# A change to a kernel

A Trainium2 kernel in Tile. Each change is traced through the code before it is run; then its result is given, and at the end why.

## The inputs

From the reference program:

~~~python
D_MODEL = 1024
BATCH = 1
SEQ = 1024
DEPTH = 1
DEC_BATCH = 1
DEC_SEQ = 64
PAST_LEN = 256
CHUNK = 64
SB_HEADS = 16
SB_HEAD_DIM = 64
SB_WIDTH = SB_HEADS * SB_HEAD_DIM
CONV_CH = D_MODEL
CONV_WIDTH = 31
MEM_TOKENS = 256
MEM_HEADS = 4
MEM_HEAD_DIM = D_MODEL // MEM_HEADS
MEM_WIDTH = MEM_HEADS * MEM_HEAD_DIM
N_BRANCH = 3
FFN_DIM = 2816
FFN_CONV_WIDTH = 3
Q_BLOCK = 128
NORM_EPS = 1e-6
IN_WIDTH = 3 * SB_WIDTH + 2 * CONV_CH + MEM_WIDTH + N_BRANCH * D_MODEL
kernel_name = 'stickbreak_conformer_memory_streaming_encoder'
_drawn_inputs = setup_inputs
def setup_inputs(seed: int = 0) -> dict:
    key = jax.random.key(seed)
    ks = iter(jax.random.split(key, 40))
    def nrm(shape, scale=1.0):
        return jax.random.normal(next(ks), shape, jnp.float32) * scale
    def gain(shape):
        return 1.0 + nrm(shape, 0.02)
    L = DEPTH
    return {
        'x_prompt': nrm((BATCH, SEQ, D_MODEL)),
        'x_sample': nrm((DEC_BATCH, DEC_SEQ, D_MODEL)),
        'mem_prompt': nrm((BATCH, MEM_TOKENS, D_MODEL)),
        'cache_sb_k': nrm((L, DEC_BATCH, SB_HEADS, PAST_LEN, SB_HEAD_DIM)),
        'cache_sb_v': nrm((L, DEC_BATCH, SB_HEADS, PAST_LEN, SB_HEAD_DIM)),
        'state_conv': nrm((L, DEC_BATCH, CONV_WIDTH - 1, CONV_CH), 0.5),
        'state_ffn_conv': nrm((L, DEC_BATCH, FFN_CONV_WIDTH - 1, 2 * FFN_DIM)),
        'cache_mem_k': nrm((L, DEC_BATCH, MEM_HEADS, MEM_TOKENS, MEM_HEAD_DIM)),
        'cache_mem_v': nrm((L, DEC_BATCH, MEM_HEADS, MEM_TOKENS, MEM_HEAD_DIM)),
        'g_mem': gain((L, D_MODEL)),
        'w_mem_kv': nrm((L, D_MODEL, 2 * MEM_WIDTH), D_MODEL ** -0.5),
        'g_mix_pre': gain((L, D_MODEL)),
        'g_mix_post': gain((L, D_MODEL)),
        'w_in': nrm((L, D_MODEL, IN_WIDTH), D_MODEL ** -0.5),
        'w_sb_o': nrm((L, SB_WIDTH, D_MODEL), SB_WIDTH ** -0.5),
        'conv_dw_w': nrm((L, CONV_WIDTH, CONV_CH), CONV_WIDTH ** -0.5),
        'conv_dw_b': nrm((L, CONV_CH), 0.02),
        'conv_ln_g': gain((L, CONV_CH)),
        'conv_ln_b': nrm((L, CONV_CH), 0.02),
        'w_conv_o': nrm((L, CONV_CH, D_MODEL), CONV_CH ** -0.5),
        'w_mem_o': nrm((L, MEM_WIDTH, D_MODEL), MEM_WIDTH ** -0.5),
        'w_out': nrm((L, D_MODEL, D_MODEL), D_MODEL ** -0.5),
        'g_ffn_pre': gain((L, D_MODEL)),
        'g_ffn_post': gain((L, D_MODEL)),
        'w_ffn_up': nrm((L, D_MODEL, 2 * FFN_DIM), D_MODEL ** -0.5),
        'ffn_dw_w': nrm((L, FFN_CONV_WIDTH, 2 * FFN_DIM), FFN_CONV_WIDTH ** -0.5),
        'w_ffn_down': nrm((L, FFN_DIM, D_MODEL), FFN_DIM ** -0.5),
    }
def setup_inputs(seed=0):
    import zlib
    import numpy as np
    out = dict(_drawn_inputs(seed))
    spreads = {}
    factors = {'g_mem': 8.071,
     'g_mix_post': 3.441,
     'conv_ln_g': 4.233,
     'conv_ln_b': 5.188,
     'g_ffn_pre': 2.871,
     'g_ffn_post': 17.99,
     'cache_sb_k': 3.071}
    for name, (base, spread) in spreads.items():
        noise = np.random.default_rng([zlib.crc32(name.encode()), seed]).standard_normal(out[name].shape)
        drawn = base * np.exp(spread * noise) if base else spread * noise
        out[name] = __import__('jax').numpy.asarray(drawn.astype(out[name].dtype))
    for name, factor in factors.items():
        out[name] = (out[name] * factor).astype(out[name].dtype)
    return out
~~~

## The kernel

This version passes the check below. Parts that the changes do not touch are left out, as marked.

~~~python
from contextlib import ExitStack
import concourse.bass as bass
import concourse.tile as tile
from concourse import mybir
from concourse.masks import make_identity, make_upper_triangular
from concourse._compat import with_exitstack
F32 = mybir.dt.float32
F32R = mybir.dt.float32r
BF16 = mybir.dt.bfloat16
AF = mybir.ActivationFunctionType
ALU = mybir.AluOpType
AX = mybir.AxisListType
PSUM = bass.MemoryType.PSUM
DRAM = bass.MemoryType.DRAM
P = 128
D = 1024
NK = D // P
TP = 1024
TS = 64
T = TP + TS
# ... lines 21 to 27 left out
NO = TP + 2 + TS
HW = 4 * 274
CH = ((0, 364), (364, 362), (726, 362))
# ... lines 31 to 44 left out
def encoder_step(ctx: ExitStack, tc: tile.TileContext, I, O):
    nc = tc.nc
    ACT, DVE, POOL, PE, SP = nc.scalar, nc.vector, nc.gpsimd, nc.tensor, nc.sync
    cp = ctx.enter_context(tc.tile_pool(name="cp", bufs=1))
    held = ctx.enter_context(ExitStack())
    wp = held.enter_context(tc.tile_pool(name="wp", bufs=2, reuse_waits="tile"))
    hp = held.enter_context(tc.tile_pool(name="hp", bufs=NK, reuse_waits="tile"))
    banks = ctx.enter_context(ExitStack())
    pp = banks.enter_context(tc.tile_pool(name="pp", bufs=2, space=PSUM))
    dp = ctx.enter_context(tc.tile_pool(name="dp", bufs=1, space=DRAM))
    def bank(tag, name):
        return pp.tile([P, 512], F32, tag=tag, name=name, bufs={"mm": 3, "av": 1}.get(tag, 2))
# ... lines 57 to 64 left out
    mean = cp.tile([P, P], F32, name="mean")
    POOL.memset(mean, 1.0 / D)
# ... lines 67 to 81 left out
    def split(hi, lo, src):
        ACT.copy(out=hi, in_=src)
        DVE.tensor_tensor(out=lo, in0=src, in1=hi.bitcast(F32), op=ALU.subtract)
    def split_scaled(hi, lo, src, col):
        ACT.activation(hi, src, AF.Copy, scale=col)
        DVE.scalar_tensor_tensor(
            out=lo, in0=src, scalar=col, in1=hi.bitcast(F32), op0=ALU.mult, op1=ALU.subtract
# ... lines 89 to 91 left out
    units = [(nm, i) for i in range(NK) for nm in ("cb", "ca", "qm", "ga", "gb")] + [("gc", i) for i in range(NK)]
    base = {"cb": CB, "ca": CA, "qm": CM, "ga": GA, "gb": GB, "gc": GC}
# ... lines 94 to 104 left out
            r = wp.tile([P, NK, P], F32, tag="wraw", name=f"wraw{i}", bufs=3)
# ... lines 106 to 114 left out
            hi = wp.tile([P, NK, P], F32R, tag="whi", name=f"whi{i}")
# ... lines 116 to 118 left out
    def next_w(ahead=2):
# ... lines 120 to 127 left out
        raws.pop(i, None)
        return ready.pop(i)
# ... lines 130 to 135 left out
    def dense_steps(r, chunks, evac, name, kouter=False, ahead=2, tags=("mm",) * 3, lag=0):
        w = next_w(ahead)
        if kouter:
            ps = [bank(tags[i], f"{name}_{i}") for i in range(len(chunks))]
            order = [(k + lag * (ci == 2), ci, k) for k in range(NK) for ci in range(len(chunks))]
            for _, ci, k in sorted(order):
                t0, n = chunks[ci]
                mms(ps[ci][:, :n], w, r, k, (slice(None), slice(t0, t0 + n)), k == 0, k == NK - 1)
                if k == NK - 1:
                    evac(ps[ci][:, :n], t0, n)
                yield k == NK - 1
            return
        for ci, (t0, n) in enumerate(chunks):
            ps = bank(tags[ci], f"{name}_{ci}")
            for k in range(NK):
                mms(ps[:, :n], w, r, k, (slice(None), slice(t0, t0 + n)), k == 0, k == NK - 1)
                if k == NK - 1:
                    evac(ps[:, :n], t0, n)
                yield k == NK - 1
    def dense(*args, **kw):
        for end in dense_steps(*args, **kw):
            if end:
                yield
    def run(g):
        for _ in g:
            pass
    def act_rows(name):
        hi = [hp.tile([P, HW], F32R, tag="ah", name=f"{name}h{k}")[:, :T] for k in range(NK)]
        lo = [hp.tile([P, HW], F32R, tag="al", name=f"{name}l{k}")[:, :T] for k in range(NK)]
        return hi, lo
    def rstd_of(ms, n, pool, name, tag="rstd", bufs=4):
        r = pool.tile([P, 1], F32, tag=tag, name=name, bufs=bufs)
        POOL.tensor_scalar(out=r[:n], in0=ms[:n], scalar1=EPS, scalar2=None, op0=ALU.add)
        POOL.tensor_tensor(out=r[:n], in0=r[:n], in1=mhalf[:n], op=ALU.pow)
        return r
    def segs(t0, n, gap):
        out = []
        if t0 < TP:
            m = min(n, TP - t0)
            out.append((0, m, t0))
        if t0 + n > TP:
            s = max(t0, TP)
            out.append((s - t0, t0 + n - s, s + gap))
        return out
    def layer_norm(t, tile_of):
# ... lines 181 to 190 stand in the diff
        PE.matmul(mu[:, :n], mean, s[:, :n], start=True, stop=True)
# ... lines 192 to 198 stand in the diff
        PE.matmul(var[:n, 0:1], s[:, :n], mean[:, 0:1], start=True, stop=True)
# ... lines 200 to 206 stand in the diff
        yield
        rs = bank("z", f"lrs{t}")
        PE.matmul(rs[:, :n], mean[:n, :], dg[:n, :n], start=True, stop=True)
# ... lines 210 to 217 stand in the diff
    with ExitStack() as st:
        ep = st.enter_context(tc.tile_pool(name="ep", bufs=1, reuse_waits="tile"))
        cw = ep.tile([P, 248], F32, name="cw")
        cst = ep.tile([P, NK * 30], F32, name="cst")
        grow = ep.tile([NK, P], F32, tag="cs", name="grow", bufs=2)
        SP.dma_start(out=grow, in_=I["g_mem"][0].rearrange("(r c) -> r c", c=P))
        def token_tile(src, n, name, tag):
            xt = ep.tile([P, D], F32, tag=tag, name=name, bufs={"qm": 4, "sg": 1}.get(tag, 2))
            SP.dma_start(out=xt[:n], in_=src)
            return xt
        def rstd_raw(xt, n, name, tag="rstd", bufs=4):
            junk = ep.tile([P, D], BF16, tag="junk", name=f"junk_{name}", bufs=1)
            ms = ep.tile([P, 1], F32, tag="ms", name=f"ms_{name}", bufs=4)
            ACT.activation(junk[:n], xt[:n], AF.Square, scale=1.0 / 32.0, accum_out=ms[:n])
            return rstd_of(ms, n, ep, f"rstd_{name}", tag, bufs)
        def norm(xt, n, name):
            r = rstd_raw(xt, n, name)
            DVE.tensor_scalar_mul(xt[:n], xt[:n], r[:n, 0:1])
        def turn(tiles, hi, lo, t0, gcol, name):
            n = sum(m for _, m in tiles)
            def piece(k):
                ps = bank("z" if k % 2 else "tr", f"{name}_{k}")
                o = 0
                for xt, m in tiles:
                    PE.transpose(ps[:, o : o + m], xt[:m, k * P : (k + 1) * P], ident[:m, :m])
                    o += m
                split_scaled(hi(k)[:, t0 : t0 + n], lo(k)[:, t0 : t0 + n], ps[:, :n], gcol[:, k : k + 1])
            return [lambda k=k: piece(k) for k in range(NK)]
        def x_tile(t):
            src = I["x_prompt"][0][t * P : (t + 1) * P, :] if t < 8 else I["x_sample"][0]
            return token_tile(src, rows_of(t), f"x{t}", XTAG[t])
        def vec_in(rows, n, c):
            ps = bank("tr", f"vecT{c}")
            PE.transpose(ps[:, :n], rows, ident[:n, :n])
            (DVE.tensor_copy if c == 0 else ACT.copy)(out=vec[:, c : c + n], in_=ps[:, :n])
        XTAG = ("qm",) * 4 + ("gt", "gt", "u", "u", "sg")
        hT = act_rows("h")
# ... lines 255 to 262 left out
        def vec_rows():
            rows = ep.tile([40, P], F32, tag="cs", name="vrows", bufs=2)
# ... lines 265 to 267 left out
        def x_group(ts):
            return [lambda t=t: norm(xts[t], rows_of(t), f"x{t}") for t in ts] + turn(
                [(xts[t], rows_of(t)) for t in ts], lambda k: hT[0][k], lambda k: hT[1][k], ts[0] * P, g_pre_c, f"xT{ts[0]}"
            )
        def small_inputs():
            r31 = ep.tile([124, 2, P], F32, tag="kf", name="r31", bufs=2)
            SP.dma_start(out=r31, in_=I["conv_dw_w"][0].rearrange("t (k c) -> (t k) c", c=P).rearrange("(a r) c -> r a c", r=124))
            r3 = ep.tile([66, 2, P], F32, tag="kf", name="r3", bufs=2)
            SP.dma_start(out=r3, in_=I["ffn_dw_w"][0].rearrange("t (k c) -> (t k) c", c=P).rearrange("(a r) c -> r a c", r=66))
            rst = ep.tile([30, D], F32, tag="acc", name="rst", bufs=2)
            SP.dma_start(out=rst, in_=I["state_conv"][0, 0])
            rfs = ep.tile([88, P], F32, tag="cs", name="rfs", bufs=2)
# ... lines 280 to 300 left out
        with tc.manual_schedule(engines={mybir.EngineType.Activation}):
# ... lines 302 to 306 left out
        def mem_kv(kv):
            acc = [bank(tag, f"mkv{kv}_{i}") for i, tag in enumerate(("mm", "mm", "mm", "av"))]
            for k in range(NK):
                wh, wl = (w.rearrange("p k c -> p (k c)") for w in next_w())
                for i, ps in enumerate(acc):
# ... lines 312 to 316 left out
                if k < NK - 1:
                    yield
            stage = []
            for a in range(2):
                st = ep.tile([P, D], F32, tag="ost", name=f"mst{kv}{a}", bufs=2)
                ACT.activation(st[:, 0:512], acc[2 * a], AF.Copy, scale=rmem[a][:, 0:1])
                DVE.tensor_scalar_mul(st[:, 512:D], acc[2 * a + 1], rmem[a][:, 0:1])
# ... lines 324 to 329 left out
            yield
# ... lines 331 to 346 left out
        def drain(n):
            owed[0] += n
            while owed[0] >= 1 and bg:
                bg.pop(0)()
                owed[0] -= 1
            owed[0] = min(owed[0], 1.0)
        def conv_ops(i, u):
            acc = ep.tile([P, 1118], F32, tag="acc", name=f"acc{i}", bufs=2)
            def first():
                ACT.activation(acc, u[:, 0:1118], AF.Identity, bias=cb_c[:, i : i + 1], scale=cw[:, i : i + 1])
            def tap(t):
                DVE.scalar_tensor_tensor(
                    out=acc, in0=u[:, t : t + 1118], scalar=cw[:, t * 8 + i : t * 8 + i + 1], in1=acc,
                    op0=ALU.mult, op1=ALU.add,
                )
            def last():
                SP.dma_start(out=d_cc[i * P : (i + 1) * P, 0:TP], in_=acc[:, 0:TP])
                SP.dma_start(out=d_cc[i * P : (i + 1) * P, TP:T], in_=acc[:, 1054:1118])
            return [first] + [lambda t=t: tap(t) for t in range(1, 31)] + [last]
        def conv_state(i, u):
            tp = bank("tr", f"cs{i}")
            PE.transpose(tp[:30, 0:P], u[:, 1024:1054], ident)
            PE.transpose(tp[:30, P : 2 * P], u[:, 1118:1148], ident)
            cs = ep.tile([30, 2 * P], F32, tag="cs", name=f"cso{i}", bufs=2)
            ACT.copy(out=cs, in_=tp[:30, : 2 * P])
            SP.dma_start(out=O["conv_state_prompt"][0, 0][:, i * P : (i + 1) * P], in_=cs[:, 0:P])
            SP.dma_start(out=O["conv_state_sample"][0, 0][:, i * P : (i + 1) * P], in_=cs[:, P : 2 * P])
        def mem_attention(h, qh, ql):
            ost = [ep.tile([P, T], F32, tag="ost", name=f"ost{h}{j}", bufs=2) for j in range(2)]
            kr = ep.tile([P, 2, 256], F32, tag="mst", name=f"ckr{h}", bufs=2)
# ... lines 377 to 379 left out
            ckh = ep.tile([P, 2, 256], F32R, tag="ck", name=f"ckh{h}", bufs=2)
            ckl = ep.tile([P, 2, 256], F32R, tag="ck", name=f"ckl{h}", bufs=2)
# ... lines 382 to 386 left out
            yield
# ... lines 388 to 394 left out
            def softmax(sc, n, m, pt, name):
                mx = ep.tile([P, 2], F32, tag="mx", name=f"mx{name}", bufs=4)
                sm = ep.tile([P, 2], F32, tag="sm", name=f"sm{name}", bufs=4)
                DVE.tensor_reduce(
                    out=mx[:n, :m], in_=sc[:n, : 256 * m].rearrange("p (a b) -> p a b", b=256), op=ALU.max, axis=AX.X
                )
                DVE.tensor_scalar_mul(mx[:n, :m], mx[:n, :m], -1.0 / 16.0)
                for a in range(m):
                    ACT.activation(
                        pt[:n, a, :], sc[:n, a * 256 : (a + 1) * 256], AF.Exp, bias=mx[:n, a : a + 1],
                        scale=1.0 / 16.0, accum_out=sm[:n, a : a + 1],
                    )
                DVE.reciprocal(sm[:n, :m], sm[:n, :m])
                for a in range(m):
                    DVE.tensor_scalar_mul(pt[:n, a, :], pt[:n, a, :], sm[:n, a : a + 1])
            for g in range(2):
                pt = ep.tile([P, 4, 256], F32, tag="b", name=f"mp{h}{g}", bufs=4)
                for b in range(2):
                    sc = bank("z", f"msc{h}{g}{b}")
                    for a in range(2):
                        scores(sc[:, a * 256 : (a + 1) * 256], 4 * g + 2 * b + a, mkh[h], mkl[h])
                    softmax(sc, P, 2, pt[:, 2 * b : 2 * b + 2, :], f"{h}{g}{b}")
                    yield
                yield
                ph = ep.tile([P, 2, 512], F32R, tag="b", name=f"mph{h}{g}", bufs=4)
                pl = ep.tile([P, 2, 512], F32R, tag="b", name=f"mpl{h}{g}", bufs=4)
                for a in range(2):
                    tp = bank("tr", f"mpT{h}{g}{a}")
                    for t in range(4):
                        PE.transpose(tp[:, t * P : (t + 1) * P], pt[:, t, a * P : (a + 1) * P], ident)
                    split(ph[:, a, :], pl[:, a, :], tp)
                yield
                for j in range(2):
                    o = bank("z", f"mo{h}{g}{j}")
                    c = slice(h * 256 + j * P, h * 256 + (j + 1) * P)
                    for a in range(2):
                        PE.matmul(o, mvh[a][:, c], ph[:, a, :], start=a == 0, stop=False)
                        PE.matmul(o, mvh[a][:, c], pl[:, a, :], start=False, stop=False)
                        PE.matmul(o, mvl[a][:, c], ph[:, a, :], start=False, stop=a == 1)
                    ACT.copy(out=ost[j][:, g * 512 : (g + 1) * 512], in_=o)
                yield
            sc = bank("z", f"msc{h}s")
# ... lines 437 to 447 stand in the diff
                    PE.matmul(
                        o[:, j * TS : (j + 1) * TS], vr[:, a, j * P : (j + 1) * P], pf[:, a * TS : (a + 1) * TS],
                        start=a == 0, stop=a == 1,
                    )
            for j in range(2):
                ACT.copy(out=ost[j][:, TP:T], in_=o[:, j * TS : (j + 1) * TS])
                SP.dma_start(out=d_om[(2 * h + j) * P : (2 * h + j + 1) * P, :], in_=ost[j])
            yield
        mem_gens = []
        def step_mem(n=1):
            for _ in range(n):
                while mem_gens:
                    try:
                        next(mem_gens[0])
# ... lines 462 to 473 stand in the diff
        def conv_b(i):
            sg = ep.tile([P, T], F32, tag="sg", name=f"sg{i}", bufs=1)
            u = ep.tile([P, 1148], F32, tag="u", name=f"u{i}", bufs=2)
            us[i] = (sg, u)
            def evac(ps, t0, n):
                ACT.activation(sg[:, t0 : t0 + n], ps, AF.Sigmoid)
            yield from dense(hT, CH, evac, f"cb{i}")
        def conv_a(i):
            sg, u = us[i]
            def evac(ps, t0, n):
                for o, m, c in segs(t0, n, 60):
                    c0 = c + 30 if c < TP else c
                    DVE.tensor_tensor(
                        out=u[:, c0 : c0 + m], in0=ps[:, o : o + m], in1=sg[:, t0 + o : t0 + o + m], op=ALU.mult
                    )
            yield from dense(hT, CH, evac, f"ca{i}")
        def start_conv(i):
            drain(len(bg))
            _, u = us.pop(i)
            POOL.memset(u[:, 0:30], 0.0)
            POOL.tensor_copy(out=u[:, 1054:1084], in_=cst[:, i * 30 : (i + 1) * 30])
            bg.extend(conv_ops(i, u))
            conv_state(i, u)
        def mem_q(i):
            qmh[i] = ep.tile([P, T], F32R, tag="qm", name=f"qmh{i}", bufs=4)
            qml[i] = ep.tile([P, T], F32R, tag="qm", name=f"qml{i}", bufs=4)
            def evac(ps, t0, n):
                split(qmh[i][:, t0 : t0 + n], qml[i][:, t0 : t0 + n], ps)
            yield from dense(hT, CH, evac, f"qm{i}")
        def pace(g, ops):
            for _ in g:
                drain(ops)
                step_mem()
        todo = [None] * 3
        vrows = []
        slab = 0
        for kv in range(2):
            for _ in mem_kv(kv):
                slab += 1
                if slab == 6:
                    rmem += [rstd_raw(mt[i], P, f"mem{i}", "rmem", 2) for i in range(2)]
                if slab < NT:
                    xts.append(x_tile(slab))
                if slab == 1:
                    vrows.append(vec_rows())
                if slab == 2:
                    vec_in(vrows[0], 40, NK)
                if slab in (4, 8, 9):
                    todo += x_group({4: (0, 1, 2, 3), 8: (4, 5, 6, 7), 9: (8,)}[slab])
                if slab == 8:
                    todo += [lambda h=h: key_turn(h) for h in range(4)]
                if slab == 10:
                    todo.append(small_inputs)
                for _ in range(4):
                    if todo and (f := todo.pop(0)):
                        f()
# ... lines 530 to 540 stand in the diff
            elif nm == "ca":
                pace(conv_a(i), 2.2)
                start_conv(i)
            elif nm == "qm":
                pace(mem_q(i), 2.2)
# ... lines 546 to 565 stand in the diff
            step_mem()
        while live:
            g = live.pop(0)
            if next(g, 0) is None:
# ... lines 570 to 577 stand in the diff
        kept = []
        def project(p, S):
            waiting = []
            def free():
                return p < 2 or all(u.over for u in weave.units[p - 2])
            def keep_q():
                if "qd" not in S:
                    for nm in ("qd", "ql"):
                        S[nm] = [ap.tile([P, T], F32R, tag=nm, name=f"{nm}{p}{i}", bufs=4) for i in range(2)]
                for ps, t0, n in waiting:
                    c = slice(t0, t0 + n)
                    split(S["qd"][0][:, c], S["ql"][0][:, c], ps)
                    weave.work((n, n))
                waiting.clear()
            for end in dense_steps(hT, QCH, lambda *a: waiting.append(a), f"q{p}"):
                if waiting and free():
                    keep_q()
                yield end
            if waiting:
                weave.until(free)
                keep_q()
            for q in (S["qd"], S["ql"]):
                for d, s, e in ((1, 64, 64), (1, 0, 64), (0, 64, 0)):
                    SP.dma_start(out=q[d][s : s + 64, :].bitcast(F32), in_=q[0][e : e + 64, :].bitcast(F32))
            vpast = ap.tile([P, 2, P], F32, tag="vpr", name=f"vpr{p}", bufs=2)
            def load_past(dst, src):
                for i in range(2):
                    SP.dma_start(
                        out=dst[:, :, 64 * i : 64 * i + 64], in_=src[0, 0, 2 * p + i].rearrange("(a p) d -> p a d", p=P)
                    )
            load_past(vpast, I["cache_sb_v"])
            S["vpast"] = vpast
            def token_major(ps, t0, n, nm, out_p, out_s, after=None, guard=None):
                weave.until(lambda: len(kept) < 2)
                kept.append((nm, t0))
                f = ap.tile([P, 384], F32, tag="kvf", name=f"{nm}f{p}_{t0}", bufs=2)
                ACT.copy(out=f[:, :n], in_=ps)
                done = weave.work((n, 0))
                def turn():
                    kept.remove((nm, t0))
                    tp = bank("tr", f"{nm}T{p}_{t0}")
# ... lines 619 to 624 left out
                    sg = ap.tile([P, 384], F32, tag="kvs", name=f"{nm}s{p}_{t0}", bufs=2)
                    ACT.copy(out=sg[:, : m * P], in_=tp[:, : m * P])
                    if after:
                        after(tp, m)
                    for i in range(2):
                        SP.dma_start(
                            out=out_p[0, 0, 2 * p + i, t0 : t0 + m * P].rearrange("(a p) d -> p a d", p=P),
                            in_=sg[:, : m * P].rearrange("p (a c) -> p a c", c=P)[:, :, 64 * i : 64 * i + 64],
                        )
                    if rest:
                        sn = sg[P - rest :, m * P : m * P + P]
                        ACT.copy(out=sn, in_=tp[P - rest :, m * P : m * P + P])
                        if nm == "v":
                            DVE.tensor_copy(out=S["vn"][P - rest :, :], in_=sn)
                        for i in range(2):
                            SP.dma_start(out=out_s[0, 0, 2 * p + i], in_=sn[:, 64 * i : 64 * i + 64])
                weave.late(turn, done, n, after is not None, guard)
# ... lines 642 to 646 left out
            def k_split(dst, ps, c):
                n = c.stop - c.start
                hi = ap.tile([P, 384], F32R, tag="kh", name=f"kh{p}_{n}_{c.start}", bufs=2)
# ... lines 650 to 663 left out
            yield from dense_steps(hT, QCH, evac_k, f"k{p}")
# ... lines 665 to 679 left out
            yield from dense_steps(hT, QCH, evac_v, f"v{p}", kouter=p == NK - 1, lag=3)
        def stick(rows, groups, n, be, r):
            for zt, c0, m in groups:
                ACT.activation(be[:rows, c0 : c0 + m], zt[:rows, :m], AF.Sigmoid, scale=0.125)
                ACT.activation(r[:rows, c0 : c0 + m], zt[:rows, :m], AF.Sigmoid, scale=-0.125)
        def sticks(rows, n, be, r):
            rv = r[:rows, 0:n][:, ::-1]
            DVE.tensor_tensor_scan(out=rv, data0=rv, data1=rv, initial=1.0, op0=ALU.mult, op1=ALU.min)
            DVE.tensor_tensor(out=be[:rows, 0 : n - 1], in0=be[:rows, 0 : n - 1], in1=r[:rows, 1:n], op=ALU.mult)
        def unit(p, S, i, c):
            hr = slice(64 * i, 64 * i + 64)
            qd, ql, ks = S["qd"][i], S["ql"][i], S["ks"][i]
            bes, scores, rest = [], [], []
            def score(tb, gi, k0, m, cell):
                q = slice(tb * P, (tb + 1) * P)
                n = P * (tb + 1)
                if gi == 0:
                    if tb < 4:
                        be = ap.tile([P, 512], F32, tag="bes", name=f"be{p}{i}{tb}", bufs=4)
                        cell.append(ap.tile([P, 512], F32, tag="rs", name=f"r{p}{i}{tb}", bufs=2))
# ... lines 700 to 702 left out
                    bes.append(be)
                z = bank("z", f"z{p}{i}{tb}_{k0}")
                kk = slice(k0, k0 + m)
                PE.matmul(z[:, :m], qd[:, q], ks[:, kk], start=True, stop=False)
                dg = k0 <= tb * P < k0 + m
                PE.matmul(z[:, :m], ql[:, q], ks[:, kk], start=False, stop=not dg)
                if dg:
                    o = tb * P - k0
                    PE.matmul(z[:, o : o + P], identb, maskb, start=False, stop=True)
                be, r = bes[-1], cell[0]
# ... lines 713 to 722 left out
            acc = []
            def turn(b):
# ... lines 725 to 727 left out
                if b < c:
                    for a in range(2):
                        for e in range(2):
                            o = a * 256 + e * P
                            PE.transpose(tp[:, o : o + P], bes[e][:, (2 * b + a) * P : (2 * b + a + 1) * P], ident)
                    split(hi, lo, tp)
                    order = ((2 * b, 0, 0), (2 * b + 1, 0, 256))
                else:
                    PE.transpose(tp[:, 0:P], bes[1][:, (2 * c + 1) * P : (2 * c + 2) * P], ident)
                    for e in range(2):
                        PE.transpose(tp[:, (1 + e) * P : (2 + e) * P], bes[e][:, 2 * c * P : (2 * c + 1) * P], ident)
                    split(hi[:, 0:384], lo[:, 0:384], tp[:, 0:384])
                    order = ((2 * c, 0, P), (2 * c + 1, P, 0))
                split_of[b] = (hi, lo, order)
            def values(b):
                if b == 0:
                    acc.append(bank("av", f"av{p}{i}{c}"))
                av = acc[0]
                hi, lo, order = split_of.pop(b)
                for j, t0, o in order:
# ... lines 748 to 750 left out
                if b == c:
# ... lines 752 to 754 left out
                    os_ = ap.tile([P, 256], F32, tag="os", name=f"os{p}{i}{c}", bufs=2)
                    DVE.tensor_tensor(out=os_[hr, :], in0=av[hr, :256], in1=tmp[hr, :], op=ALU.add)
# ... lines 757 to 759 left out
        def sample_unit(p, S, i):
# ... lines 761 to 764 left out
            def scores():
# ... lines 766 to 771 left out
                be = ap.tile([P, 512], F32, tag="bes", name=f"bes{p}{i}", bufs=4)
                r = ap.tile([P, 512], F32, tag="rs", name=f"rs{p}{i}", bufs=2)
# ... lines 774 to 776 left out
            def turn():
# ... lines 778 to 781 left out
                sf = ap.tile([P, 3 * TS], F32, tag="sf", name=f"sf{p}{i}", bufs=1)
                ACT.copy(
                    out=sf.rearrange("p (a t) -> p a t", a=3),
                    in_=tp[:, : 3 * P].rearrange("p (a t) -> p a t", a=3)[:, :, P - TS :],
                )
                cell.append(sf)
            def values():
                sf = cell[1]
                av = bank("av", f"avs{p}{i}")
                for a in range(2):
                    PE.matmul(av[:, :TS], S["vpast"][:, a, :], sf[:, a * TS : (a + 1) * TS], start=a == 0, stop=False)
                PE.matmul(av[:, :TS], S["vn"], sf[:, 2 * TS :], start=False, stop=True)
                os_ = ap.tile([P, 256], F32, tag="os", name=f"oss{p}{i}", bufs=2)
# ... lines 795 to 801 left out
        class Line:
# ... lines 803 to 816 left out
            def end(self):
                return self.busy[-1][1] if self.busy else 0.0
        class Weave:
# ... lines 820 to 834 left out
            def work(self, sizes, at=None):
                at = (self.now if at is None else at) + self.HOP
# ... lines 837 to 841 left out
            def add(self, units):
# ... lines 843 to 847 left out
            def value(self, force):
# ... lines 849 to 851 left out
                self.vq.pop(0)
# ... lines 853 to 858 left out
            def later(self, force):
# ... lines 860 to 864 left out
                self.lq.pop(0)
# ... lines 866 to 871 left out
            def turn(self, force):
# ... lines 873 to 875 left out
                self.tq.pop(0)
# ... lines 877 to 881 left out
                g, long = u.values.pop(0)
# ... lines 883 to 886 left out
            def score(self, force):
# ... lines 888 to 890 left out
                behind = max(self.act.end, self.dve.end) - self.now > self.BACK
                if not force and (self.zq_ready > self.now or self.z_free[-2] > self.now or self.r_free[-2] > self.now or behind):
                    return 0.0
                self.zq.pop(0)
# ... lines 895 to 903 left out
                    done = self.dve.put(done, self.dve_time(scan))
                    self.r_free.append(done)
                    u.ready = max(u.ready, done + 0.15)
                if last:
                    self.tq += [(u, g, k, i == 0, i == len(u.turns) - 1) for i, (g, k) in enumerate(u.turns)]
                return took
            def take(self, force=False):
                for queue, piece in ((self.vq, self.value), (self.lq, self.later), (self.tq, self.turn), (self.zq, self.score)):
                    if queue and (took := piece(force)):
                        self.now += took
                        return took
                return 0.0
            def left(self):
                return self.zq or self.tq or self.vq or self.lq
            def mix(self, steps):
                for i, _ in enumerate(steps):
                    if i % (3 * NK) == 0:
                        self.work((1024, 1024))
                    self.now += self.STEP
                    while self.left() and self.take():
                        pass
            def until(self, cond):
                n = 0
                while not cond():
                    if not self.take():
                        self.now += 0.1
                        n += 1
                        if n > 60:
                            self.take(force=True)
                            n = 0
            def finish(self):
                self.until(lambda: not self.left())
        weave = Weave()
        def attend(p, S):
            units = []
            for i in range(2):
# ... lines 940 to 946 stand in the diff
            return ap.tile([P, w], F32, tag=tag, name=name, bufs=bufs)[:, : shape[1]]
        def beside_norms(steps):
# ... lines 949 to 960 stand in the diff
                            live.append(g)
                yield
            while live:
                g = live.pop(0)
                if next(g, 0) is None:
                    live.append(g)
        S = {}
        weave.mix(beside_norms(project(0, S)))
        for p in range(NK - 1):
            attend(p, S)
            S = {}
            weave.mix(project(p + 1, S))
        attend(NK - 1, S)
        mem_ops = act_rows("om")
        def mem_row(k):
            raw = ap.tile([P, T], F32, tag="qd", name=f"omr{k}", bufs=4)
            SP.dma_start(out=raw, in_=d_om[k * P : (k + 1) * P, :])
            split(mem_ops[0][k], mem_ops[1][k], raw)
        for k in range(5):
            mem_row(k)
        for _ in range(8):
            if not weave.take():
                weave.now += 0.46
        def silu_row(k):
            raw = ap.tile([P, T], F32, tag="qd", name=f"cvr{k}", bufs=4)
            SP.dma_start(out=raw, in_=d_silu[k * P : (k + 1) * P, :])
            return raw
        def mem_out(m):
            gt = ap.tile([P, T], F32, tag="ks", name=f"mgt{m}", bufs=4)
            SP.dma_start(out=gt, in_=d_gate[2][m * P : (m + 1) * P, :])
            def evac(ps, t0, n):
                DVE.tensor_tensor(out=gt[:, t0 : t0 + n], in0=ps, in1=gt[:, t0 : t0 + n], op=ALU.mult)
            late_rows = list(range(5, NK)) if m == 0 else []
            for i, end in enumerate(dense_steps(mem_ops, CH, evac, f"mo{m}", kouter=m in (0, NK - 1))):
                if late_rows and i % 3 == 0:
                    mem_row(late_rows.pop(0))
                yield end
# ... lines 998 to 1007 left out
    NG = 274
    RW = 2 + 4 * NG
    right = ctx.enter_context(ExitStack())
    op = right.enter_context(tc.tile_pool(name="op", bufs=1, side="right", reuse_waits="tile"))
# ... lines 1012 to 1019 left out
    def project_out(j, ops, name, before, after):
        for m in range(NK):
# ... lines 1022 to 1025 left out
            def evac(ps, t0, n):
                g = gt[:, t0 : t0 + n]
                DVE.tensor_tensor(out=g, in0=ps, in1=g, op=ALU.mult)
                mg = merged[:, m, t0 : t0 + n]
                DVE.tensor_tensor(out=mg, in0=mg, in1=g, op=ALU.add)
            last = name == "sb" and m == NK - 1
            run(dense(
                ops, CH, evac, f"{name}{m}", kouter=m in (0, NK - 1) and not last,
# ... lines 1034 to 1039 left out
    X, ws = [None, None], []
# ... lines 1041 to 1043 left out
    def sub(out, a, b):
        DVE.tensor_tensor(out=out, in0=a, in1=b, op=ALU.subtract)
    y_tiles = tuple(range(NT))
    ow = ctx.enter_context(ExitStack())
    opw = ow.enter_context(tc.tile_pool(name="opw", bufs=1, reuse_waits="tile"))
# ... lines 1049 to 1051 left out
        raw = wp.tile([P, D], F32, tag="wraw", name=f"wor{k}", bufs=3)
# ... lines 1053 to 1064 left out
    def turn_bank(name):
        return bank("tr", name) if ff is None else ff.tile([P, 2, 512], F32, tag="ff", name=name, bufs=4)[:, 0, :]
    def turn_some(dt, gap=0.6, rest=1.2):
        now[0] += dt
        if turns and turns[0][0] <= now[0] and turned[0] + gap <= now[0]:
            turns.pop(0)[1]()
            turned[0] = now[0]
        if others and othered[0] + rest <= now[0]:
            others.pop(0)()
            othered[0] = now[0]
    def residual(t):
        xt = wp.tile([P, D], F32, tag="wraw", name=f"xr{t}", bufs=3)
# ... lines 1077 to 1082 left out
        hi = wp.tile([P, NK, P], F32R, tag="whi", name=f"mgh{t}")
# ... lines 1084 to 1091 left out
    def finish(t, xt, ys):
# ... lines 1093 to 1096 left out
        if t == 8:
            ysum = op.tile([P, T], F32, tag="row", name="ysum", bufs=4)[:, :D]
            for e in range(2):
                c = slice(e * 512, e * 512 + 512)
                ACT.copy(out=ysum[:n, c], in_=ys[e][TS : 2 * TS, :])
                DVE.tensor_tensor(out=ysum[:n, c], in0=ysum[:n, c], in1=ys[e][:n, :], op=ALU.add)
# ... lines 1103 to 1105 left out
        POOL.tensor_tensor(out=ms[:n, 0:1], in0=ms[:n, 0:1], in1=ms[:n, 1:2], op=ALU.add)
        r = rstd_of(ms[:, 0:1], n, op, f"or{t}")
        for e in range(2):
            c = slice(e * 512, e * 512 + 512)
            DVE.scalar_tensor_tensor(out=tt[:n, c], in0=yv[e], scalar=r[:n, 0:1], in1=gpost[:n, c], op0=ALU.mult, op1=ALU.mult)
        DVE.tensor_tensor(out=xt[:n], in0=xt[:n], in1=tt[:n], op=ALU.add)
# ... lines 1112 to 1115 left out
        DVE.tensor_scalar_mul(tt[:n], xt[:n], r2[:n, 0:1])
        return tt, n
    def turn_group(group, wait, then):
        t0 = group[0][0]
        c0 = 2 + (t0 * P if t0 < 8 else TP + 2)
        w = sum(m for _, _, m in group)
        def piece(k):
            ps = turn_bank(f"h2T{t0}_{k}")
            o = 0
            for _, xx, m in group:
# ... lines 1126 to 1133 left out
    def tiles_a():
        X[0] = x_tiles(
# ... lines 1136 to 1138 left out
    def sums(g, j0, j1):
        if g == 0 and X[0] is None:
# ... lines 1141 to 1143 left out
        def form(j, src):
            return lambda: split(*(x[:, :, j0:j1] for x in X[g][j]), src)
# ... lines 1146 to 1166 left out
    def w_tile(pool, tag, name, bufs=None):
# ... lines 1168 to 1172 left out
    for oi, t in enumerate(y_tiles):
# ... lines 1174 to 1178 left out
        elif oi + 1 == NT - 1:
            xts[y_tiles[oi + 1]] = residual(y_tiles[oi + 1])
        elif oi + 2 == NT - 1:
            gate_w.append(wp.tile([P, NK, P], F32, tag="wraw", name="gw0", bufs=3))
            value_w.append(op.tile([P, NK, P], F32, name="vw0"))
            w_load(0)
        ys = [bank("mm" if oi % 2 else "z", f"y{t}_{e}") for e in range(2)]
# ... lines 1186 to 1194 left out
        tt, n = finish(t, xts.pop(t), ys)
        group.append((t, tt, n))
        if t not in (0, 2, 5):
            then = THEN.get(group[0][0])
# ... lines 1199 to 1202 left out
    ff = banks.enter_context(tc.tile_pool(name="ff", bufs=4, space=PSUM, reuse_waits="tile"))
    bp = held.enter_context(tc.tile_pool(name="bp", bufs=1, reuse_waits="tile"))
    wf = [wp.tile([P, NK, P], F32R, tag=("whi", "wlo")[j % 2], name=f"wf{j}") for j in range(4)]
    wf.append(w_tile(op, "row", "wf4", 4).bitcast(F32R))
    wf.append(wp.tile([P, NK, P], F32, tag="wraw", name="wf5", bufs=3).bitcast(F32R))
    wf.append(w_tile(op, "row", "wf6", 4).bitcast(F32R))
    gate_w.append(wp.tile([P, NK, P], F32, tag="wraw", name="gw1", bufs=3))
# ... lines 1210 to 1213 left out
    def w_form(f, j):
# ... lines 1215 to 1219 left out
        if j == 1:
            DVE.tensor_tensor(out=s1, in0=w21, in1=w22, op=ALU.add)
            sub(s2, s1, w11)
        elif j == 2:
            sub(s3, w11, w21)
        elif j == 4:
# ... lines 1226 to 1230 left out
    def product(f, j, gs, steps=None):
        both = ff.tile([P, 2, 512], F32, tag="ff", name=f"ff{f}_{j}{gs[0]}", bufs=4)
        w = wf[j]
        for i, g in enumerate(gs):
            xh, xl = X[g][j]
            ps = both[:, i, :NG]
            for k in range(4):
# ... lines 1238 to 1240 left out
                if steps:
                    steps(0.4)
# ... lines 1243 to 1246 left out
        def add(out, a):
            DVE.tensor_tensor(out=out, in0=a, in1=ps, op=ALU.add)
# ... lines 1249 to 1251 left out
        elif j == P6:
            add(g2, g1)
        elif j == P7:
            add(v1, g2)
        elif j == P5:
            add(g2, g2)
            add(v2, v1)
        elif j == P3:
            add(g2, g2)
        elif j == P2:
            add(g1, g1)
        else:
            add(v1, v1)
    fl = flast.rearrange("p (r f) -> p f r", r=4)
    def conv(f, half):
        raw, m = mf[:, 2 * half + f % 2, :], half * NF + f
        acc = mf[:, 4 + (2 * f + half) % 3, 0:NO]
# ... lines 1269 to 1271 left out
        ACT.activation(acc, raw[:, 0:NO], AF.Copy, scale=fw[:, m : m + 1])
        for t in (1, 2):
            DVE.scalar_tensor_tensor(
                out=acc, in0=raw[:, t : NO + t], scalar=fw[:, t * 44 + m : t * 44 + m + 1], in1=acc,
                op0=ALU.mult, op1=ALU.add,
            )
        return acc
    accs = {}
    def after(f, j):
        if j == 0:
            accs[f] = conv(f, 0)
        elif j == 1:
            ACT.activation(accs[f], accs[f], AF.Gelu_apprx_tanh)
            accs[f, "v"] = conv(f, 1)
        elif j == 3:
            ga, va = accs.pop(f), accs.pop((f, "v"))
            DVE.tensor_tensor(out=ga, in0=ga, in1=va, op=ALU.mult)
# ... lines 1289 to 1292 left out
    X[1] = x_tiles(lambda j, e: bp.tile([P, 4, NG], F32R, name=f"xb{j}{e}"))
    for j in range(7):
        product(0, j, (0,), lambda dt: turn_some(dt, 0.7, 0.4))
    while turns or others:
# ... lines 1297 to 1312 left out
    yp = ctx.enter_context(tc.tile_pool(name="yp", bufs=8, space=PSUM, reuse_waits="tile"))
    gp = ctx.enter_context(tc.tile_pool(name="gp", bufs=1, reuse_waits="tile"))
# ... lines 1315 to 1323 left out
    def g_load(f0, nf, t0, nt):
        hi, lo = (gp.tile([P, GC], F32R, tag=f"g{e}", name=f"g{f0}_{t0}{e}", bufs=2) for e in "hl")
        n = nt * nf
        raw = gp.tile([P, GC], F32, tag="gr", name=f"g{f0}_{t0}r", bufs=2)[:, :n]
# ... lines 1328 to 1338 left out
    def down(y, f, g, i, c, e):
# ... lines 1340 to 1343 left out
        PE.matmul(y, gh[:, i, c], wl[:, HALF[e]], start=False, stop=last and gl is None)
        if gl is not None:
# ... lines 1346 to 1350 left out
    def close_half(t, y, e, o, ms):
        n = rows_of(t)
        c = HALF[e]
        if t == 8:
            ACT.copy(out=o[:n, c], in_=y[TS : 2 * TS, :])
            DVE.tensor_tensor(out=o[:n, c], in0=o[:n, c], in1=y[:n, :], op=ALU.add)
            y = o[:, c]
        ACT.activation(junk[:n], y[:n], AF.Square, scale=1.0 / 32.0, accum_out=ms[:n, e : e + 1])
        DVE.tensor_tensor(out=o[:n, c], in0=y[:n], in1=gpo[:n, c], op=ALU.mult)
    def close(t, o, ms):
        n = rows_of(t)
        r = gp.tile([P, 1], F32, tag="rstd", name=f"fr{t}", bufs=4)
        POOL.tensor_scalar(out=r[:n], in0=ms[:n, 1:2], scalar1=ms[:n, 0:1], scalar2=EPS, op0=ALU.add, op1=ALU.add)
        POOL.tensor_tensor(out=r[:n], in0=r[:n], in1=mhalf[:n], op=ALU.pow)
        dst = O["y_prompt"][0][t * P : (t + 1) * P, :] if t < 8 else O["y_sample"][0]
        x1 = x1s.pop(t)
        for c in HALF if t == 7 else (slice(0, D),):
            DVE.scalar_tensor_tensor(out=o[:n, c], in0=o[:n, c], scalar=r[:n, 0:1], in1=x1[:n, c], op0=ALU.mult, op1=ALU.add)
            SP.dma_start(out=dst[:, c], in_=o[:n, c])
    def y_banks(t):
        return [yp.tile([P, 512], F32, tag="y", name=f"dn{t}_{e}", bufs=8) for e in range(2)]
# ... lines 1372 to 1382 left out
    for f in range(NF):
# ... lines 1384 to 1390 left out
        if f == 5:
# ... lines 1392 to 1399 left out
            late = ctx.enter_context(tc.tile_pool(name="late", bufs=1, reuse_waits="tile"))
            gpo = late.tile([P, D], F32, name="gfpost")
            junk = late.tile([P, 512], BF16, name="junk")
# ... lines 1403 to 1423 left out
    for t in rest:
# ... lines 1425 to 1427 left out
        for f0, nf in CHUNK:
            i += 1
            load_chunk(i)
            g = loaded.pop((t, f0))
# ... lines 1432 to 1457 left out
def kernel(**inputs):
# ... lines 1459 to 1463 left out
    for name in _INS:
        a = np.ascontiguousarray(inputs[name])
        arrays[f"in_{name}"] = a
        ins[name] = nc.dram_tensor(f"in_{name}", a.shape, mybir.dt.from_np(a.dtype), kind="ExternalInput").ap()
    for name, shape in _OUTS:
        outs[name] = nc.dram_tensor(f"out_{name}", shape, F32, kind="ExternalOutput").ap()
# ... lines 1470 to 1472 left out
    return tuple(r.results[0][f"out_{name}"] for name, _ in _OUTS)
~~~

## The check

Each version is built for the chip and then run in the instruction-level simulator with its race detector on. The run must end, and the outputs must be finite and agree with the reference within bounds. A version can fail by a data race, a semaphore race, a deadlock, NaN or inf, wrong values, a read of memory that it has not written, or a refusal by the build. The simulator fills memory that was never written with NaN and refuses most reads of bytes that still belong to an earlier tile. Tile gives a tile its slot at its first write; tiles of one tag take their slots in the order in which the code first writes them, while other ready work may be reordered; a deadlock over slots is found when the kernel is built.

## Change 1, to the kernel above

~~~diff
--- before.py
+++ after.py
@@ -181,10 +181,11 @@
         n = rows_of(t)
         cols = slice(t * P, t * P + n)
         def big(kind):
-            return tile_of(kind, [P, NK * P], f"l{kind}{t}").rearrange("p (k t) -> p k t", k=NK)[:, :, :n]
+            return tile_of(kind, [P, NK * P], f"l{kind}{t}", t).rearrange("p (k t) -> p k t", k=NK)[:, :, :n]
         ct = big("c")
         SP.dma_start(out=ct, in_=d_cc[:, cols].rearrange("(k p) t -> p k t", p=P))
-        s = tile_of("s", [P, P], f"ls{t}")
+        yield
+        s = tile_of("s", [P, P], f"ls{t}", t)
         DVE.tensor_reduce(out=s[:, :n], in_=ct.rearrange("p k t -> p t k"), op=ALU.add, axis=AX.X)
         yield
         mu = bank("z", f"lmu{t}")
@@ -192,7 +193,7 @@
         DVE.tensor_tensor(out=ct, in0=ct, in1=mu[:, :n].unsqueeze(1).to_broadcast([P, NK, n]), op=ALU.subtract)
         sq = big("q")
         ACT.activation(sq, ct, AF.Square)
-        s = tile_of("v", [P, P], f"lv{t}")
+        s = tile_of("v", [P, P], f"lv{t}", t)
         DVE.tensor_reduce(out=s[:, :n], in_=sq.rearrange("p k t -> p t k"), op=ALU.add, axis=AX.X)
         yield
         var = bank("av", f"lvar{t}")
@@ -200,7 +201,7 @@
         vr = lnr[:n, t : t + 1]
         ACT.activation(vr, var[:n, 0:1], AF.Identity, bias=epsc[:n, 0:1])
         POOL.tensor_tensor(out=vr, in0=vr, in1=mhalf[:n], op=ALU.pow)
-        dg = tile_of("d", [P, P], f"ld{t}")
+        dg = tile_of("d", [P, P], f"ld{t}", t)
         DVE.tensor_scalar(
             out=dg[:n, :n], in0=ident[:n, :n], scalar1=vr, scalar2=float(D), op0=ALU.mult, op1=ALU.mult
         )
@@ -210,8 +211,9 @@
         DVE.tensor_tensor(out=ct, in0=ct, in1=rs[:, :n].unsqueeze(1).to_broadcast([P, NK, n]), op=ALU.mult)
         for k in range(NK):
             ACT.activation(ct[:, k, :], ct[:, k, :], AF.Identity, bias=lb_c[:, k : k + 1], scale=lg_c[:, k : k + 1])
-        ACT.activation(sq, ct, AF.Sigmoid)
-        DVE.tensor_tensor(out=ct, in0=ct, in1=sq, op=ALU.mult)
+        sg = big("q")
+        ACT.activation(sg, ct, AF.Sigmoid)
+        DVE.tensor_tensor(out=ct, in0=ct, in1=sg, op=ALU.mult)
         SP.dma_start(out=d_silu[:, cols].rearrange("(k p) t -> p k t", p=P), in_=ct)
         yield
     norms = list(range(NT))
@@ -437,11 +439,13 @@
             scores(sc[:TS, :256], 8, ckh, ckl)
             pt = ep.tile([TS, 1, 256], F32, tag="pts", name=f"mp{h}s", bufs=1)
             softmax(sc, TS, 1, pt, f"{h}s")
+            yield
             tp = bank("tr", f"mpT{h}s")
             for a in range(2):
                 PE.transpose(tp[:, a * TS : (a + 1) * TS], pt[:, 0, a * P : (a + 1) * P], ident[:TS, :TS])
             pf = ep.tile([P, 2 * TS], F32, tag="cs", name=f"mpf{h}", bufs=2)
             ACT.copy(out=pf, in_=tp[:, : 2 * TS])
+            yield
             o = bank("z", f"mo{h}s")
             for j in range(2):
                 for a in range(2):
@@ -462,12 +466,12 @@
                         break
                     except StopIteration:
                         mem_gens.pop(0)
-        def gate(j, i):
+        def gate(j, i, steps=dense):
             gt = ep.tile([P, T], F32, tag="gt", name=f"gt{j}_{i}", bufs=2)
             def evac(ps, t0, n):
                 ACT.activation(gt[:, t0 : t0 + n], ps, AF.Sigmoid)
-            for _ in dense(hT, CH, evac, f"g{j}_{i}"):
-                yield
+            for end in steps(hT, CH, evac, f"g{j}_{i}"):
+                yield end
             SP.dma_start(out=d_gate[j][i * P : (i + 1) * P, :], in_=gt)
         qmh, qml = {}, {}
         us = {}
@@ -530,11 +534,14 @@
         todo += [lambda a=a: value_split(a) for a in range(2)]
         for f in todo:
             f()
-        def ep_tile(kind, shape, name):
-            tag, bufs = {"c": ("qm", 4), "q": ("u", 2), "s": ("mst", 2), "v": ("ck", 2), "d": ("cs", 2)}[kind]
+        def ep_tile(kind, shape, name, t):
+            tag, bufs = {"q": ("u", 2), "s": ("kf", 2), "v": ("mst", 2), "d": ("cs", 2)}.get(kind) or (
+                (("acc", 2),) * 2 + (("sg", 1),) + (("qm", 4),) * 4 + (("acc", 2),)
+            )[t]
             return ep.tile(shape, F32, tag=tag, name=name, bufs=bufs)
         live = []
         ticks = 0
+        order = ctx.enter_context(ExitStack())
         for nm, i in units:
             if nm == "cb":
                 pace(conv_b(i), 2.2)
@@ -546,20 +553,23 @@
                 if i % 2:
                     mem_gens.append(mem_attention(i // 2, [qmh[i - 1], qmh[i]], [qml[i - 1], qml[i]]))
             elif nm == "gc":
-                for _ in gate(2, i):
-                    step_mem()
+                if i == 1:
+                    order.enter_context(tc.manual_schedule(engines={mybir.EngineType.PE}))
+                for end in gate(2, i, dense_steps):
+                    if end:
+                        step_mem()
                     if bg:
-                        drain(3)
-                    elif not mem_gens:
-                        ticks += 2.6
-                        while ticks >= 1:
-                            ticks -= 1
-                            if len(live) < 3 and norms and len(norms) > 1:
-                                live.append(layer_norm(norms.pop(0), ep_tile))
-                            if live:
-                                g = live.pop(0)
-                                if next(g, 0) is None:
-                                    live.append(g)
+                        if end:
+                            drain(3)
+                        continue
+                    ticks += 1
+                    if ticks % 5 == 0:
+                        if len(live) < 3 and len(norms) > 1:
+                            live.append(layer_norm(norms.pop(0), ep_tile))
+                        if live:
+                            g = live.pop(0)
+                            if next(g, 0) is None:
+                                live.append(g)
             else:
                 pace(gate(("ga", "gb").index(nm), i), 1.8)
         while mem_gens:
@@ -570,8 +580,6 @@
                 live.append(g)
     with ExitStack() as st:
         ap = st.enter_context(tc.tile_pool(name="atp", bufs=1, reuse_waits="tile"))
-        order = ctx.enter_context(ExitStack())
-        order.enter_context(tc.manual_schedule(engines={mybir.EngineType.PE}))
         vn_of = [ap.tile([P, P], F32, name=f"vn{i}") for i in range(2)]
         for i in range(2):
             POOL.memset(vn_of[i][0 : P - TS, :], 0.0)
@@ -940,7 +948,7 @@
                 units += [unit(p, S, i, c) for c in (0, 2, 1, 3)] + [sample_unit(p, S, i)]
             weave.units.append(units)
             weave.add(units)
-        def ap_tile(kind, shape, name):
+        def ap_tile(kind, shape, name, t):
             tag, bufs, w = {
                 "c": ("be7", 1, 1024), "q": ("r1", 1, 1024), "s": ("os", 2, 256), "v": ("os", 2, 256), "d": ("sf", 1, 192)
             }[kind]
@@ -949,12 +957,9 @@
             live, count = [], 0
             for _ in steps:
                 count += 1
-                if count in (1, 2) and norms:
-                    live.append(layer_norm(norms.pop(0), ap_tile))
-                    next(live[-1])
-                if count >= 30 and count % 5 == 0:
-                    if len(live) < 2 and norms:
-                        live.append(layer_norm(norms.pop(0), ap_tile))
+                if count == 1:
+                    live += [layer_norm(t, ap_tile) for t in norms]
+                if count in (1, 10) or count >= 30 and count % 5 == 0:
                     if live:
                         g = live.pop(0)
                         if next(g, 0) is None:
~~~

### Trace

1. Hunks in order.
- `layer_norm`: passes `t` to `tile_of`, gains a `yield` after the `ct` load, and takes a second "q" tile `sg` for the sigmoid.
- `mem_attention` tail: two new yields, around `tp`/`pf`.
- `gate`: takes a `steps` function and yields `end`.
- `ep_tile`: new tags. "c" goes by `t` to acc, acc, sg, qm×4, acc; "s" goes to kf and "v" to mst.
- `order` moves up, and the PE manual schedule starts at gate `gc` 1.
- The `gc` loop now counts single matmul steps, and norms advance on every fifth tick.
- The attention phase no longer enters the manual schedule itself.
- `ap_tile` takes `t`.
- `beside_norms`: makes generators for all remaining `norms` at count 1 and advances at counts 1 and 10, then every fifth from 30.

2. Index range of the "c" tuple. It has 2+1+4+1 = 8 entries, t = 0..7. The pop is guarded by `len(norms) > 1`, so t = 8 never reaches `ep_tile`. For the other kinds `.get(kind)` is truthy, so the tuple is not indexed. Shapes: "c" needs 1024 floats, against acc 1118, sg 1088 and qm 1088. "q" has 1024 against u 1148. "s" has 128 against kf 256. The slots do not grow.

3. Second "q" tile. `sq` is now last read by the `tensor_reduce` in its own segment, and `sg` lives inside one segment. Neither is held across a yield, so two u slots rotate with no wait on a later PE instruction. `sg` is written by `ACT.activation(sg, ct, AF.Sigmoid)` before the multiply reads it.

4. "s", "v" and "d" with three live norms and two slots each, under manual PE order. The third `s` waits for the first norm's mu matmul. The third norm's own mu is emitted after that one, so PE order agrees with slot order. The same holds for `v` (var) and `d` (rs). No cycle arises there.

5. qm and mst against the last memory head. `mem_attention(3)` starts after qm7. Its printed yields are 1 + 5 + 5 + 3 = 14. Steps come from ga7 (3), gb7 (3), gc0 (3), gc1 (3) and gc2, so it ends near gc2's second chunk. Some lines of that function are left out. The first qm "c" tile is t = 3, far later by the count below, so its slot is freed by PE work emitted earlier.

6. How many norms start in the `gc` loop? `dense_steps` yields once per k: 3 chunks × 8 = 24 per gate, 8 gates = 192 yields. A tick counts only when `bg` is empty.
`conv_ops` for i = 7 gives 1 + 30 + 1 = 32 operations. Before gc0 they are drained by mem_q (3 × 2.2) and ga, gb (6 × 1.8), 17.4 in all, plus a carry of at most 1. At least 14 remain.
Drains of 3 happen only at chunk ends: gc0 takes 9, gc1's first end 3, and its second end the rest. Ticks then run over 8 yields of gc1 and 6 × 24 of gc2..gc7: 152 ticks, hence 30 advances.

7. Length of one norm: five yields (after load, after s, after v, after dg, at the end), so a sixth `next` is needed to drop it. With at most three live, by hand:
- Advances 1, 2 and 3 add norms 0, 1 and 2.
- Norm 0 is dropped at advance 13, and 3 joins at 14.
- Norm 1 is dropped at 18, and 4 joins at 19.
- Norm 2 is dropped at 20, and 5 joins at 21.
- Norm 3 would be dropped at 31, and 6 would join at 32. Norm 4 would be dropped at 36, and 7 would join at 37.

Thirty advances therefore start norms 0..5 only. `while live` finishes those but starts none. `norms` leaves the block as [6, 7, 8].

8. Is this sensitive to the drain count? Norm 7 needs advance 37, that is 185 ticks of 192 yields. `bg` is non-empty at the start of gc0, and the first drain comes at its eighth yield, so at most 184 ticks are possible. Norms 7 and 8 remain in any case, so at least two norms go to `ap_tile`.

9. What happens to them? `live += [layer_norm(t, ap_tile) for t in norms]` gives [6, 7, 8], rotated round robin. "c" maps to `("be7", 1, 1024)`, a single slot. Emission:
- Count 1: the `SP.dma_start` into c6.
- Count 10: the load into c7, whose first write needs the be7 slot.
- Count 30: c8.
- Count 35: the sum of 6. Count 40: the sum of 7, reading c7. Count 45: the sum of 8.
- Count 50: `PE.matmul(mu...)` for 6.
- Count 55: `PE.matmul(mu...)` for 7.
- Only after that come var6, var7, var8 and then rs6.

c6 is still used after rs6: the multiply by `rs`, the activations, the sigmoid product and the store into `d_silu`. Its slot is released only after that store.

10. Can the scheduler reorder out of this? The PE manual schedule was entered at `i == 1` on `order`, which hangs on `ctx`, and no printed line closes it before `project(0, S)`. PE therefore takes mu7 before var6 and rs6. mu7 needs s7, s7 needs c7, c7 needs be7 released by c6, c6 needs rs6, and rs6 stands behind mu7 on PE. The cycle is closed. If project 0 ran out of counts, the trailing `while live` loop would keep the same rotation. With only [7, 8] left, mu8 before rs7 gives the same cycle.

11. Would the preceding version meet it? It advanced 2.6 times per chunk end with five `next` calls per norm. About 18 ends after the memory heads give 46 advances, enough to start norms 0..7, so only norm 8 reached the single be7 slot. The slower advance and the sixth step are what leave more.

12. Other places. The interleaved PE matmuls of a norm use banks "z" and "av", and the gate uses "mm", so no accumulation group shares a bank. The added yields around `pf` keep its write before its matmul. Bytes stay ordered by the tile waits, so no race or stale read is met earlier.

13. Weighing: the slot cycle over be7 is fixed by PE program order and does not depend on timing. It should be met when the kernel is built, ahead of any numerical outcome. The forecast is a deadlock.

Verdict before the run: it deadlocks (chance of passing: 6 in 100).

### Result

The version deadlocked.

~~~text
DeadlockException: Deadlock detected!
Tile lc7_6349 (needed by I-6350, InstDMACopy from kernel.py::186) is waiting for a slot of tag 'be7' of pool 'atp' (bufs=1); all of that tag's slots are held by lc6_6313.
Tile vpr2_7896 (needed by I-7897, InstDMACopy from kernel.py::613) is waiting for a slot of tag 'vpr' of pool 'atp' (bufs=2); all of that tag's slots are held by vpr0_6404, vpr1_6994.
Tile whi68_6760 (needed by I-6762, InstTensorCopy from kernel.py::83) is waiting for a slot of tag 'whi' of pool 'wp' (bufs=2); all of that tag's slots are held by whi66_6414, whi67_6552.
Tile wraw71_7328 (needed by I-7329, InstDMACopy from kernel.py::110) is waiting for a slot of tag 'wraw' of pool 'wp' (bufs=3); all of that tag's slots are held by wraw68_6556, wraw69_6764, wraw70_7008.
If the tiles on a line above must be live at the same time, raise bufs= for their tag or give some of them another tag.
  line 1475, in kernel: with tile.TileContext(nc) as tc:
~~~

## Trying a fix

Steps 9 and 10 found this: lc7_6349 (I-6350, line 186) needs the single be7 slot that lc6_6313 holds. A repair must put the mean matmul of norm 7 behind the last matmul of norm 6, in both rotating loops of `beside_norms`; the vpr, whi and wraw lines follow from it.

~~~diff
--- before.py
+++ after.py
@@ -964,10 +964,10 @@
                         g = live.pop(0)
                         if next(g, 0) is None:
-                            live.append(g)
+                            live.insert(0, g)
                 yield
             while live:
                 g = live.pop(0)
                 if next(g, 0) is None:
-                    live.append(g)
+                    live.insert(0, g)
         S = {}
         weave.mix(beside_norms(project(0, S)))
~~~

With `live.insert(0, g)` each norm finishes before the next one issues its load, so every wait for be7, r1, os or sf points to TensorE work emitted earlier. No tile is added or enlarged. The closing loop still drains what is left of the three norms before `attend(0, S)`. The remaining risk is a second fault behind the deadlock, in the left-out lines or the earlier PE manual order; that seems small. Chance of passing: 86 in 100.

The patched version passed the check.

The pass confirms that working off one norm at a time clears the deadlock; the patched version was not run on a chip. It cures the fault. Of the leftover norms, 6 and 7 still advance beside `project(0, S)`, but the norms no longer interleave with one another, which the single be7 slot did not allow in any case. "A repair must put" is too strong: enough slots for "c", or a single leftover from the `gc` loop, would also break this cycle, by the slot rule. "Every wait" for TensorE work is loose too: the be7 slot is freed by the store into `d_silu`, which in turn needs the norm's last matmul. The two changed loops were not tested apart.

## Why change 1 failed

The deciding rule comes from the trace's slot-order argument and the settled slot rule: work that frees a one-slot tile cannot be ordered behind work that needs its successor. The `os` tag closes the cycle as well: s and v share it, and the s tiles of norms 7 and 8 are first written ahead of v6, which rs6 needs through var6 and dg6. Before the change the same single slot stood, likely protected because the faster pace left only norm 8.

On a chip. The build stops while the instructions are being ordered, so no program exists and nothing reaches a chip.

The trace in hindsight. Steps 6 to 10 decided it, and their counts hold on a recount. The pass of the patched version, which changes only the rotation, bears out the order of steps 9 and 10. The PE link in step 10 is not printed by the message. Steps 5 and 11 lean partly on left-out lines of `mem_attention`, and step 11's 46 advances were not run. Step 10 closes the cycle through PE alone and does not name the `os` order, which closes it too. No second fault was named, and the run showed none.

To carry over. When a change slows a paced generator or lengthens it by a yield, count how many instances are left for the next phase. Then, for a one-slot tag under manual PE order, check that no matmul that needs an instance's tile is emitted before a matmul that the release of the previous holder needs.
